# A change to a kernel

A Trainium2 kernel in Tile. Each change is traced through the code before it is run; then its result is given, and at the end why.

## The inputs

From the reference program:

~~~python
D_MODEL = 2048
BATCH = 1
SEQ = 256
DEPTH = 2
N_MEM = 256
EPS = 1e-6
DN_QK_HEADS = 16
DN_V_HEADS = 32
DN_HEAD_DIM = 128
DN_QK_WIDTH = DN_QK_HEADS * DN_HEAD_DIM
DN_V_WIDTH = DN_V_HEADS * DN_HEAD_DIM
DN_CONV_WIDTH = 5
DN_CHUNK = 64
DN_CONV_CH = 2 * DN_QK_WIDTH + DN_V_WIDTH
POOL_WINDOWS = (2, 4, 8, 16)
POOL_GROUPS = 4
POOL_WIDTH = DN_V_WIDTH
POOL_GROUP_WIDTH = POOL_WIDTH // POOL_GROUPS
XA_HEADS = 4
XA_HEAD_DIM = D_MODEL // 4
XA_WIDTH = XA_HEADS * XA_HEAD_DIM
INNER = POOL_WIDTH + XA_WIDTH
POOL_IN = POOL_WIDTH + XA_WIDTH + INNER
DN_IN = DN_CONV_CH + XA_WIDTH + INNER + 4 * DN_V_HEADS
N_POOL_LAYERS = (DEPTH + 1) // 2
N_DN_LAYERS = DEPTH // 2
kernel_name = "hybrid_pool_deltanet_memxattn_encoder"
_drawn_inputs = setup_inputs
def setup_inputs(seed: int = 0) -> dict:
    key = jax.random.key(seed)
    ks = jax.random.split(key, 16)
    f32 = jnp.float32
    nrm = lambda k, shape, fan_in: jax.random.normal(k, shape, f32) * (fan_in ** -0.5)
    x = jax.random.normal(ks[0], (BATCH, SEQ, D_MODEL), f32)
    mem = jax.random.normal(ks[1], (BATCH, N_MEM, D_MODEL), f32)
    norm_w = 1.0 + 0.05 * jax.random.normal(ks[2], (DEPTH, D_MODEL), f32)
    mem_norm_w = 1.0 + 0.05 * jax.random.normal(ks[3], (DEPTH, D_MODEL), f32)
    w_kv_mem = nrm(ks[4], (DEPTH, D_MODEL, 2 * XA_WIDTH), D_MODEL)
    w_out = nrm(ks[5], (DEPTH, INNER, D_MODEL), INNER)
    pool_w_in = nrm(ks[6], (N_POOL_LAYERS, D_MODEL, POOL_IN), D_MODEL)
    pool_w_group = nrm(ks[7], (N_POOL_LAYERS, POOL_GROUPS, POOL_GROUP_WIDTH, POOL_GROUP_WIDTH), POOL_GROUP_WIDTH)
    pool_scale = 1.0 + 0.1 * jax.random.normal(ks[8], (N_POOL_LAYERS, POOL_WIDTH), f32)
    dn_w_in = nrm(ks[9], (N_DN_LAYERS, D_MODEL, DN_IN), D_MODEL)
    dn_conv_w = nrm(ks[10], (N_DN_LAYERS, DN_CONV_WIDTH, DN_CONV_CH), DN_CONV_WIDTH)
    dn_a_log = jnp.log(jax.random.uniform(ks[11], (N_DN_LAYERS, 2, DN_V_HEADS), f32, minval=1.0, maxval=16.0))
    dt = jnp.exp(jax.random.uniform(ks[12], (N_DN_LAYERS, 2, DN_V_HEADS), f32,
                                    minval=float(np.log(1e-3)), maxval=float(np.log(1e-1))))
    dn_dt_bias = dt + jnp.log(-jnp.expm1(-dt))
    dn_norm_w = 1.0 + 0.05 * jax.random.normal(ks[13], (N_DN_LAYERS, DN_HEAD_DIM), f32)
    final_norm_w = 1.0 + 0.05 * jax.random.normal(ks[14], (D_MODEL,), f32)
    return {'x': x, 'mem': mem, 'norm_w': norm_w, 'mem_norm_w': mem_norm_w, 'w_kv_mem': w_kv_mem,
            'w_out': w_out, 'pool_w_in': pool_w_in, 'pool_w_group': pool_w_group, 'pool_scale': pool_scale,
            'dn_w_in': dn_w_in, 'dn_conv_w': dn_conv_w, 'dn_a_log': dn_a_log, 'dn_dt_bias': dn_dt_bias,
            'dn_norm_w': dn_norm_w, 'final_norm_w': final_norm_w}
def setup_inputs(seed=0):
    import zlib
    import numpy as np
    out = dict(_drawn_inputs(seed))
    spreads = {}
    factors = {'mem_norm_w': 8.0, 'dn_norm_w': 8.103}
    for name, (base, spread) in spreads.items():
        noise = np.random.default_rng([zlib.crc32(name.encode()), seed]).standard_normal(out[name].shape)
        drawn = base * np.exp(spread * noise) if base else spread * noise
        out[name] = jnp.asarray(drawn.astype(out[name].dtype))
    for name, factor in factors.items():
        out[name] = (out[name] * factor).astype(out[name].dtype)
    return out
~~~

## The kernel

This version passes the check below. Parts that the changes do not touch are left out, as marked.

~~~python
from contextlib import ExitStack
import numpy as np
import concourse.bass as bass
import concourse.tile as tile
from concourse import mybir
from concourse._compat import with_exitstack
F32 = mybir.dt.float32
F32R = mybir.dt.float32r
I32 = mybir.dt.int32
AF = mybir.ActivationFunctionType
ALU = mybir.AluOpType
AX = mybir.AxisListType
PSUM = bass.MemoryType.PSUM
P = 128
S = 256
D = 2048
KT = D // P
EPS = 1e-6
HC = 8
WINDOWS = (2, 4, 8, 16)
XA_SCALE = 512 ** -0.5
DN_SCALE = 128 ** -0.5
W_RAW_BUFS = 4
W_SPLIT_BUFS = 3
PS_DENSE = 3
PS_CHAIN = 3
# ... lines 27 to 33 stand in the diff
P_NORM = 600
US = 1300.0
Y_CONV = 9.0
Y_INV = 14.2
Y_STEP = 1.0
Y_UA = 1.8
Y_ATT = 2.24
Y_FAC = 5.08
Y_ROW = 0.86
Y_VT = 15.61
Y_LEV0 = 2.0
Y_INV_LAST = 15.8
Y_FIN = 1.0
Y_LEV1 = 2.28
# ... lines 48 to 52 left out
SM_NW, SM_MW, SM_FW, SM_PS, SM_CW, SM_DN, SM_AL, SM_DT = 0, 32, 64, 80, 112, 432, 433, 434
SM_W = 435
CS_ID, CS_SEL, CS_ONE, CS_MASK = 0, 128, 192, 194
CS_KEEP, CS_W = 194, 450
class Flag:
    def __init__(self):
        self.at = None
    def set(self, at):
        self.at = at
# ... lines 62 to 66 left out
class Flow:
    def __init__(self):
        self.now, self.tasks, self.jobs, self.active = 0.0, [], [], None
    def add_job(self, body, ids, flags):
        self.jobs.append((body, ids, flags))
    def spawn(self, gen):
        self.tasks.append([gen, self.now, None])
    def _when(self, task):
        if task[2] is not None:
            return None if task[2].at is None else max(task[1], task[2].at)
# ... lines 77 to 87 left out
    def run(self, left):
        while True:
            due = [(self._when(t), t) for t in self.tasks]
            due = [(w, t) for w, t in due if w is not None]
# ... lines 92 to 95 left out
            if self.active is None and len(self.jobs) > left:
                at = [f.at for f in self.jobs[0][2]]
                if None not in at:
                    if max(at, default=0) <= self.now:
                        body, ids, _ = self.jobs.pop(0)
                        self.active = body(ids)
                    else:
                        due.append((max(at), None))
            if self.active is not None:
                if next(self.active, self) is self:
                    self.active = None
                continue
            if not due:
                break
            self.now = min(w for w, _ in due)
        assert len(self.jobs) == left, "a job waits for what never comes"
@with_exitstack
def trunk_kernel(
# ... lines 114 to 119 stand in the diff
    wv_d: bass.AP,
    wo0_d: bass.AP,
    wo1_d: bass.AP,
    pw_d: bass.AP,
    pg_d: bass.AP,
    dw_d: bass.AP,
    cst_d: bass.AP,
# ... lines 127 to 132 stand in the diff
    V, A, T = nc.vector, nc.scalar, nc.tensor
    flow = Flow()
    keep = ctx.enter_context(tc.tile_pool(name="keep", bufs=1))
    work = ctx.enter_context(tc.tile_pool(name="work", bufs=2))
    act = ctx.enter_context(tc.tile_pool(name="act", bufs=1, side="right"))
    psd = ctx.enter_context(tc.tile_pool(name="psd", bufs=PS_DENSE, space=PSUM))
    psa = ctx.enter_context(tc.tile_pool(name="psa", bufs=PS_CHAIN, space=PSUM))
# ... lines 140 to 146 stand in the diff
        t = psa.tile([P, 512], F32, tag="a", name="pa")
        return t[:, 0:n]
    def mm(out, lhsT, rhs, start=True, stop=True):
        n = 1
        for d in rhs.shape[1:]:
            n *= d
        if rhs.dtype == F32R:
            flow.now += n / 2.4 if n >= 256 else n * 1.7
        elif lhsT.shape[0] == P:
            flow.now += 4 * n / 2.4 + 4
        else:
            flow.now += 2 * n / 2.4 + 4
        T.matmul(out, lhsT=lhsT, rhs=rhs, start=start, stop=stop)
    def transpose(out, in_, idn):
        flow.now += 220
        T.transpose(out, in_, idn)
    warm = keep.tile([P, 1], F32, name="warm")
    V.memset(warm, 0.0)
    small = keep.tile([P, SM_W], F32, name="small")
    A.dma_start(out=small[:, 0:SM_FW], in_=small_d[:, 0:SM_FW])
    A.activation(out=warm, in_=warm, func=AF.Exp)
    cst = keep.tile([P, CS_KEEP], F32, name="cst")
# ... lines 169 to 176 stand in the diff
            src, shape = units[len(fetched)]
# ... lines 178 to 192 stand in the diff
    def take(i):
        stage(i + W_SPLIT_BUFS)
        fetch(i + W_SPLIT_BUFS + W_RAW_BUFS)
        w, staged[i] = staged[i], None
        return w
    def add_job(srcs, shape, body, *flags):
        first = len(units)
        units.extend((a, shape) for a in srcs)
        flow.add_job(body, [first + i for i in range(len(srcs))], flags)
    KSHAPE = [P, HC, P]
    def dense(srcs, rhs, post, *flags):
        def body(ids):
            ps = psd.tile([P, 512], F32, tag="d", name="pd")[:, 0:S]
            n = len(ids) * HC
            xs = rhs()
            for h, i in enumerate(ids):
                wh, wl = take(i)
                for kk in range(HC):
                    k = h * HC + kk
                    xh, xl = xs[k][:, 0, :], xs[k][:, 1, :]
                    mm(ps, wh[:, kk, :], xh, k == 0, False)
                    mm(ps, wh[:, kk, :], xl, False, False)
                    mm(ps, wl[:, kk, :], xh, False, k == n - 1)
                    if kk % SLICE == SLICE - 1 and k < n - 1:
                        yield
            post(ps)
        add_job(srcs, KSHAPE, body, *flags)
    def split_to(dst, src):
        A.copy(out=dst[:, 0, :], in_=src)
        V.tensor_tensor(out=dst[:, 1, :], in0=src, in1=dst[:, 0, :].bitcast(F32), op=ALU.subtract)
    def rsqrt(v, n):
        t = wt([P, 16], I32, "nt", 2)[:, 0:n]
        y = wt([P, 16], F32, "ny", 3)[:, 0:n]
        u = wt([P, 16], F32, "nu", 2)[:, 0:n]
        V.tensor_scalar(out=t, in0=v.bitcast(I32), scalar1=1, scalar2=None, op0=ALU.logical_shift_right)
        V.tensor_scalar(
            out=y.bitcast(I32), in0=t, scalar1=0x5F3759DF, scalar2=-1, op0=ALU.subtract, op1=ALU.mult
        )
        for _ in range(3):
            V.tensor_tensor(out=u, in0=y, in1=y, op=ALU.mult)
            V.scalar_tensor_tensor(out=u, in0=u, scalar=-0.5, in1=v, op0=ALU.mult, op1=ALU.mult)
            V.scalar_tensor_tensor(out=y, in0=u, scalar=1.5, in1=y, op0=ALU.add, op1=ALU.mult)
        return y
    def square_acc(acc, src, first):
        if first:
            A.activation(out=acc, in_=src, func=AF.Square)
        else:
            sq = wt([P, S], F32, "sq", SQ_BUFS)
            A.activation(out=sq, in_=src, func=AF.Square)
            V.tensor_tensor(out=acc, in0=acc, in1=sq, op=ALU.add)
    def row_of(cols, n=2):
        ps = pa(n * P)
        for j in range(n):
            mm(ps[:, j * P : (j + 1) * P], cols[:, j : j + 1].to_broadcast([P, P]), ident)
        return ps
    def col_sum(src):
        ps = pa(2)
        for j in range(2):
            mm(ps[:, j : j + 1], src[:, j * P : (j + 1) * P], ones)
        return ps
    def norm_row(acc):
        ps = col_sum(acc)
        v = wt([P, 16], F32, "nv", 2)[:, 0:2]
        V.tensor_scalar(out=v, in0=ps, scalar1=1.0 / D, scalar2=EPS, op0=ALU.mult, op1=ALU.add)
        r = rsqrt(v, 2)
        yield 3.0
        ps = row_of(r)
        row = wt([P, S], F32, "row", 1)
# ... lines 261 to 276 stand in the diff
        if layer == 0:
            tiles = []
            for c in range(8):
                fetch(c + 1 if c < W_RAW_BUFS else W_RAW_BUFS)
                mt = xt(F32)
                nc.sync.dma_start(out=mt, in_=mem_d[:, 2 * c : 2 * c + 2, :])
                tiles.append(mt)
            for c in range(8):
                if c < W_SPLIT_BUFS:
                    stage(c + 1)
                mem_split(layer, 2 * c, tiles[c])
            return tiles
        for c in range(8):
            mt = xt(F32)
            nc.gpsimd.dma_start(out=mt, in_=mem_d[:, 2 * c : 2 * c + 2, :])
            mem_split(layer, 2 * c, mt)
            yield 0.8
    ms = [None] * KT
    def mem_split(layer, k0, mt):
        for i in range(2):
            k = k0 + i
            w = small[:, SM_MW + layer * KT + k : SM_MW + layer * KT + k + 1]
            t = mr.tile([P, 2, S], F32R, tag="ms", name="ms", bufs=KT)
            A.activation(out=t[:, 0, :], in_=mt[:, i, :], func=AF.Copy, scale=w)
            V.scalar_tensor_tensor(
                out=t[:, 1, :], in0=mt[:, i, :], scalar=w, in1=t[:, 0, :].bitcast(F32),
                op0=ALU.mult, op1=ALU.subtract,
            )
            ms[k] = t
    rmem = {}
    def mem_stats(tiles, done):
        acc = wt([P, S], F32, "acc", 1)
        for c in range(8):
            for i in range(2):
                square_acc(acc, tiles[c][:, i, :], c + i == 0)
            yield 2.5
        yield 4.0
        r, row = yield from norm_row(acc)
        rc = keep.tile([P, 2], F32, name="rmem")
        V.tensor_copy(out=rc, in_=r)
        rw = mp.tile([P, S], F32, name="rwmem")
        V.tensor_copy(out=rw, in_=row)
        rmem["col"], rmem["row"] = rc, rw
        done.set(flow.now)
    kv = {}
    def mem_kv(layer, ready, stats):
        def start():
            if ("k", layer) not in kv:
                kv["k", layer] = mp.tile([P, KT, S], F32, tag="memk", name="memk", bufs=1)
                kv["v", layer] = mp.tile([P, 2, D], F32, tag="memv", name="memv", bufs=1)
        for c in range(4):
            def body(ids, c=c):
                pss = [psd.tile([P, 512], F32, tag="d", name="pd") for _ in range(2)]
                for kp, i in enumerate(ids):
                    wh, wl = take(i)
                    for kk in range(2):
                        k = kp * 2 + kk
                        for mt in range(2):
                            mh = ms[k][:, 0, mt * P : (mt + 1) * P]
                            ml = ms[k][:, 1, mt * P : (mt + 1) * P]
                            mm(pss[mt], mh, wh[:, kk, :], k == 0, False)
                            mm(pss[mt], mh, wl[:, kk, :], False, False)
                            mm(pss[mt], ml, wh[:, kk, :], False, k == KT - 1)
                        if k < KT - 1:
                            yield
                start()
                for mt in range(2):
                    A.copy(out=kv["v", layer][:, mt, c * 512 : (c + 1) * 512], in_=pss[mt])
            add_job([wv_d[layer, c, kp] for kp in range(8)], [P, 2, 512], body, ready)
        for ct in range(KT):
            def post(ps, ct=ct):
                start()
                V.tensor_tensor(out=kv["k", layer][:, ct, :], in0=ps, in1=rmem["row"], op=ALU.mult)
            dense([wk_d[layer, ct, h] for h in range(2)], lambda: ms, post, stats)
    def gate_of(ps):
        th = wt([P, S], F32, "th", 2)
        A.activation(out=th, in_=ps, func=AF.Tanh, scale=0.5)
        g = wt([P, S], F32, "gt", 5)
        V.scalar_tensor_tensor(out=g, in0=th, scalar=1.0, in1=ps, op0=ALU.add, op1=ALU.mult)
        return g
# ... lines 357 to 399 stand in the diff
        sc = pa(512).rearrange("p (s m) -> p s m", s=2)
        for st in range(2):
            for kk in range(4):
                mm(sc[:, st, :], q[kk][:, st * P : (st + 1) * P], kT[:, 4 * h + kk, :], kk == 0, kk == 3)
        mx = wt([P, 2], F32, "mx", 2)
        V.tensor_reduce(out=mx, in_=sc, axis=AX.X, op=ALU.max)
        nb = wt([P, 2], F32, "nb", 2)
        V.tensor_scalar(out=nb, in0=mx, scalar1=-XA_SCALE, scalar2=None, op0=ALU.mult)
        p = mr.tile([P, 2, S], F32, tag="ms", name="xp", bufs=KT)
        sm = wt([P, 2], F32, "smx", 2)
        for st in range(2):
            A.activation(
                out=p[:, st, :], in_=sc[:, st, :], func=AF.Exp, bias=nb[:, st : st + 1], scale=XA_SCALE,
                accum_out=sm[:, st : st + 1],
            )
        rs = wt([P, 2], F32, "rs", 2)
        V.reciprocal(out=rs, in_=sm)
        V.tensor_scalar(out=rs, in0=rs, scalar1=0.5, scalar2=None, op0=ALU.mult)
# ... lines 418 to 422 left out
        pt = pa(512).rearrange("p (m s) -> p m s", m=2)
        for mt in range(2):
            for st in range(2):
                transpose(pt[:, mt, st * P : (st + 1) * P], p[:, st, mt * P : (mt + 1) * P], ident)
        t = mr.tile([P, 2, S], F32, tag="ms", name="xpt", bufs=KT)
        for mt in range(2):
            A.activation(out=t[:, mt, :], in_=pt[:, mt, :], func=AF.Copy, scale=rmem["col"][:, mt : mt + 1])
        pT[h] = t
        done.set(flow.now + 1500)
    def attention(layer, wsrc, ct_q, ct_g, xready, kvready):
        pT = [None] * 4
        soft = [Flag() for _ in range(4)]
        yflag = [Flag() for _ in range(4)]
        ys = [[None] * 4 for _ in range(4)]
        def q_jobs(h):
            q = [None] * 4
            def mk(kk):
                def post(ps):
                    if kk % 2 == 0:
                        q2 = mr.tile([P, 2, S], F32, tag="ms", name="xq", bufs=KT)
                        q[kk], q[kk + 1] = q2[:, 0, :], q2[:, 1, :]
                    A.copy(out=q[kk], in_=ps)
                    if kk == 3:
                        flow.spawn(softmax_chain(layer, h, q, pT, soft[h]))
                return post
            for kk in range(4):
                dense([wsrc[ct_q + 4 * h + kk, i] for i in range(2)], get_xs, mk(kk), xready, kvready)
        def g_jobs(h):
            for kk in range(4):
                def post(ps, kk=kk):
                    ct = 4 * h + kk
                    g = gate_of(ps)
                    po = pa(S)
                    for mt in range(2):
                        mm(po, kv["v", layer][:, mt, ct * P : (ct + 1) * P], pT[h][:, mt, :], mt == 0, mt == 1)
                    yf = wt([P, S], F32, "yf", 2)
                    V.tensor_tensor(out=yf, in0=g, in1=po, op=ALU.mult)
                    ys[h][kk] = new_y()
                    split_to(ys[h][kk], yf)
                    if kk == 3:
                        yflag[h].set(flow.now + 2500)
                dense([wsrc[ct_g + 4 * h + kk, i] for i in range(2)], get_xs, post, soft[h])
        return q_jobs, g_jobs, ys, yflag
    mp_cm = tc.tile_pool(name="mp", bufs=1)
    mp = mp_cm.__enter__()
    mr_cm = tc.tile_pool(name="mr", bufs=1, side="right")
    mr = mr_cm.__enter__()
    mem_ready, mem_done, x_ready, kv_ready = Flag(), Flag(), Flag(), Flag()
    def start_up():
        tiles = yield from mem_tiles(0)
        mem_ready.set(0)
        yield 16.0
        nc.sync.dma_start(out=cst, in_=cst_d[:, 0:CS_KEEP])
        nc.sync.dma_start(out=small[:, SM_FW:SM_W], in_=small_d[:, SM_FW:SM_W])
        yield from mem_stats(tiles, mem_done)
        for c in range(4):
            nc.sync.dma_start(out=xT[:, 4 * c : 4 * c + 4, :], in_=x_d[:, 4 * c : 4 * c + 4, :])
        acc = wt([P, S], F32, "acc", 1)
        for k in range(KT):
            square_acc(acc, xT[:, k, :], k == 0)
# ... lines 483 to 490 stand in the diff
    q_jobs, g_jobs, ys, yf_ = attention(0, pw_d, 32, 80, x_ready, kv_ready)
    ub = []
    for i in range(2):
        u = mp.tile([P, S + 16], F32, tag=f"ub{i}", name=f"ub{i}")
        nc.gpsimd.memset(u[:, 0:8], 0.0)
        nc.gpsimd.memset(u[:, S + 8 : S + 16], 0.0)
        ub.append(u)
    cnts = {}
    pooled = [[None] * 8 for _ in range(4)]
    pflag = [Flag() for _ in range(4)]
    scale_h = keep.tile([P, 32], F32, name="scale_h")
    def u_jobs(g):
        for c in range(8):
            def post(ps, c=c):
                if c == 0:
                    cnts[g] = mr.tile([P, S], F32, tag="ms", name="cnt", bufs=KT)
                    nc.gpsimd.dma_start(out=cnts[g], in_=cnt_d[:, g, :])
                    if g == 0:
                        V.tensor_scalar(
                            out=scale_h, in0=small[:, SM_PS : SM_PS + 32], scalar1=0.5, scalar2=None, op0=ALU.mult
# ... lines 511 to 513 left out
                src, n = u, S + 16
                for lv in range(g + 1):
                    step = 1 << lv
                    n -= step
                    dst = mr.tile([P, S + 16], F32, tag="ms", name="pacc", bufs=KT)
                    V.tensor_tensor(out=dst[:, 0:n], in0=src[:, 0:n], in1=src[:, step : step + n], op=ALU.add)
                    src = dst
                off = 8 - WINDOWS[g] // 2
                m = wt([P, S], F32, "xn", SQ_BUFS)
                V.tensor_tensor(out=m, in0=src[:, off : off + S], in1=cnts[g], op=ALU.mult)
                V.tensor_tensor(out=m, in0=m, in1=u[:, 8 : S + 8], op=ALU.subtract)
                t = mr.tile([P, 2, S], F32R, tag="ms", name="ms", bufs=KT)
# ... lines 526 to 530 left out
    py = [[None] * 8 for _ in range(4)]
    pyflag = [Flag() for _ in range(4)]
    def mix_jobs(g):
# ... lines 534 to 538 left out
        def mix_job(c):
            def post(ps):
                ct = 8 * g + c
                yf = wt([P, S], F32, "yf", 2)
# ... lines 543 to 547 left out
                if c == 7:
                    pyflag[g].set(flow.now + 2500)
# ... lines 550 to 559 left out
    g_jobs(1)
    q_jobs(3)
    out_piece(wo0_d[4], Cat(ys[0], ys[1]), 8, yf_[1])
    g_jobs(2)
    g_jobs(3)
    u_jobs(0)
    out_piece(wo0_d[5], Cat(ys[2], ys[3]), 8, yf_[3])
    mix_jobs(0)
    u_jobs(1)
    out_piece(wo0_d[0], py[0], 8, pyflag[0])
    mix_jobs(1)
    u_jobs(2)
    out_piece(wo0_d[1], py[1], 8, pyflag[1])
    mix_jobs(2)
# ... lines 574 to 584 stand in the diff
        yield pyflag[3]
# ... lines 586 to 593 stand in the diff
    q_jobs, g_jobs, ys, yf_ = attention(1, dw_d, 64, 112, x_ready1, kv_ready)
    identr = keep.tile([P, P], F32R, name="identr")
    selr = keep.tile([P, 64], F32R, name="selr")
    maskr = keep.tile([P, 2, P], F32R, name="maskr")
    cwh = small[:, SM_CW : SM_CW + 320].rearrange("p (c k) -> p c k", k=5)
    nwh = keep.tile([P, 1], F32, name="nwh")
    fsel = keep.tile([P, 4], F32R, name="fsel")
    rows = keep.tile([P, 384], F32R, name="rows")
    ngc = keep.tile([P, 2, 64], F32, name="ngc")
    beta = keep.tile([P, 2, 64], F32, name="beta")
    dn_ready = Flag()
    def decay_post(ps):
        flow.spawn(decay_chain(ps))
    def decay_chain(ps):
        mask = mr.tile([P, 2, P], F32, tag="ms", name="mask", bufs=KT)
        nc.gpsimd.dma_start(out=mask, in_=cst_d[:, CS_MASK:CS_W].rearrange("p (d m) -> p d m", d=2))
        V.tensor_copy(out=identr, in_=ident)
        V.tensor_copy(out=selr, in_=cst[:, CS_SEL : CS_SEL + 64])
        V.tensor_tensor(
            out=fsel, in0=cst[:, CS_SEL : CS_SEL + 4], in1=cst[:, CS_SEL + 32 : CS_SEL + 36], op=ALU.add
        )
        V.tensor_copy(out=maskr, in_=mask)
# ... lines 616 to 618 left out
        V.tensor_scalar(out=nwh, in0=small[:, SM_DN : SM_DN + 1], scalar1=0.5, scalar2=None, op0=ALU.mult)
        def mt(shape, name):
            return mr.tile(shape, F32, tag="ms", name=name, bufs=KT)
        cum = [[mt([P, 384], "cum") for _ in range(2)] for _ in range(2)]
        for d in range(2):
            for j in range(2):
                nc.gpsimd.dma_start(out=cum[d][j], in_=cum_d[:, d, j, :])
        gb = mt([P, S], "gb")
        ax = mt([64, S], "ax")
        dtb = small[0:64, SM_DT : SM_DT + 1]
        V.tensor_scalar(out=ax, in0=ps[0:64], scalar1=dtb, scalar2=None, op0=ALU.add)
        A.activation(out=gb[64:128], in_=ps[64:128], func=AF.Exp, scale=-1.0)
        e = mt([64, S], "e")
        A.activation(out=e, in_=ax, func=AF.Abs)
        A.activation(out=e, in_=e, func=AF.Exp, scale=-1.0)
        den = mt([64, S], "den")
        V.tensor_scalar(out=den, in0=e, scalar1=2.0, scalar2=None, op0=ALU.add)
        V.reciprocal(out=den, in_=den)
        V.tensor_tensor(out=e, in0=e, in1=den, op=ALU.mult)
        V.tensor_tensor(out=den, in0=e, in1=e, op=ALU.mult)
        pl = mt([64, S], "plog")
        V.tensor_scalar(out=pl, in0=den, scalar1=2.0 / 19, scalar2=None, op0=ALU.mult)
        for n in range(17, 1, -2):
            V.scalar_tensor_tensor(out=pl, in0=pl, scalar=2.0 / n, in1=den, op0=ALU.add, op1=ALU.mult)
        V.scalar_tensor_tensor(out=pl, in0=pl, scalar=2.0, in1=e, op0=ALU.add, op1=ALU.mult)
        V.scalar_tensor_tensor(out=pl, in0=ax, scalar=0.0, in1=pl, op0=ALU.max, op1=ALU.add)
        nea = mt([64, 1], "nea")
        A.activation(out=nea, in_=small[0:64, SM_AL : SM_AL + 1], func=AF.Exp)
        V.tensor_scalar(out=gb[0:64], in0=pl, scalar1=nea, scalar2=-1.0, op0=ALU.mult, op1=ALU.mult)
        V.tensor_scalar(out=gb[64:128], in0=gb[64:128], scalar1=1.0, scalar2=None, op0=ALU.add)
        V.reciprocal(out=gb[64:128], in_=gb[64:128])
# ... lines 650 to 654 left out
        V.tensor_copy(out=gT, in_=tps[:, :, 0:64])
        V.tensor_copy(out=beta, in_=tps[:, :, 64:128])
# ... lines 657 to 662 left out
        A.copy(out=rowf, in_=rps[0:64])
        A.copy(out=rows[0:64], in_=rowf)
        V.tensor_tensor(out=rows[64:128], in0=rowf, in1=rows[0:64].bitcast(F32), op=ALU.subtract)
# ... lines 666 to 669 left out
        A.mul(out=ngc, in_=cps, mul=-1.0)
# ... lines 671 to 692 left out
    y_done = [Flag() for _ in range(8)]
    o_done = [Flag() for _ in range(8)]
    cu, tts, gpool = [], [], []
# ... lines 696 to 698 left out
        A.copy(out=u[:, 2 : S + 2], in_=ps)
        A.activation(out=a, in_=ps, func=AF.Copy, scale=cwh[:, ct, 2:3])
# ... lines 701 to 705 left out
        A.activation(out=th, in_=a, func=AF.Tanh)
        V.scalar_tensor_tensor(out=out, in0=th, scalar=1.0, in1=a, op0=ALU.add, op1=ALU.mult)
    def kq_jobs(g, *flags):
        vn = {}
        def mk(n):
# ... lines 711 to 720 left out
            def post(ps):
                t = gpool[0].tile([P, S], F32, tag="kq", name="kq", bufs=4)
                conv_silu(ps, ct, n, t)
                sq = wt([P, S], F32, "sq", SQ_BUFS)
# ... lines 725 to 734 left out
        V.tensor_tensor(out=rk2.rearrange("p i j -> p (i j)"), in0=r[:, 0:4], in1=r[:, 0:4], op=ALU.mult)
        irk = wt([P, 4], F32, "irk", 2)
        V.tensor_tensor(out=irk, in0=r[:, 0:4], in1=vf[:, 0:4], op=ALU.mult)
# ... lines 738 to 751 left out
    def v_jobs(g, *flags):
        def mk(n):
            i, h = n // 2, n % 2
            def chain(vc):
# ... lines 756 to 760 left out
                for j in range(2):
                    A.activation(
                        out=v_tiles[g][i][:, h, j, :], in_=ps[:, j, :], func=AF.Copy,
                        scale=irk[:, 2 * i + j : 2 * i + j + 1],
# ... lines 765 to 769 left out
                    v_tiles[g][i] = gpool[0].tile([P, 2, 2, P], F32, tag="vo", name="vt", bufs=6)
# ... lines 771 to 792 left out
    def group_chain(g):
        gp = gpool[0]
# ... lines 795 to 800 left out
        Ti = gp.tile([P, 32, 16], F32, tag="i2", name="Ti", bufs=CHAIN_BUFS)
# ... lines 802 to 808 left out
        for i in range(2):
            kk = gram(i, kq[i])
# ... lines 811 to 861 left out
        Dg = gp.tile([P, 2, 8, 32], F32, tag="i2", name="Dg", bufs=CHAIN_BUFS)
# ... lines 863 to 871 left out
        for j in range(31):
            n, c = 31 - j, j // 2 + 1
            tmp = gp.tile([P, 144], F32, tag="itmp", name="itmp", bufs=2)
# ... lines 875 to 884 left out
        N = gp.tile([P, 16, 32], F32, tag="i2", name="N", bufs=CHAIN_BUFS)
# ... lines 886 to 888 left out
        NT = gp.tile([P, 16, 32], F32, tag="i2", name="NT", bufs=CHAIN_BUFS)
        V.transpose(out=NT, in_=N)
# ... lines 891 to 894 left out
        for q in range(4):
# ... lines 896 to 899 left out
            src = N4[qs, :, 0:4, :] if q < 2 else NT4[qs, :, 4:8, :]
# ... lines 901 to 915 left out
        V.tensor_copy(out=Pq, in_=pps)
# ... lines 917 to 937 left out
        A.mul(out=TT4[qb(1), :, :, 0:32], in_=tps[qb(1)], mul=-1.0)
        V.tensor_scalar(out=TT4[qb(2), :, :, 32:64], in0=tps[qb(2)], scalar1=-1.0, scalar2=None, op0=ALU.mult)
        yield Y_LEV1
        lo, hi = slice(0, 64), slice(64, 128)
# ... lines 942 to 946 left out
        PP = gp.tile([P, 2, 4, 64], F32, tag="i2", name="PP", bufs=CHAIN_BUFS)
        A.copy(out=PP, in_=pps)
# ... lines 949 to 954 left out
        A.mul(out=U[lo, 0:2, 0:4, hi], in_=zps[lo], mul=-1.0)
        V.tensor_scalar(out=U[hi, 0:2, 4:8, lo], in0=zps[hi], scalar1=-1.0, scalar2=None, op0=ALU.mult)
# ... lines 957 to 962 left out
        live = list(half)
# ... lines 964 to 972 left out
    def norm_chain(g, os, so, crq):
        c2 = wt([P, 2, 2], F32, "c2", 2)
        crqf = crq.rearrange("p i j -> p (i j)")
        c2f = c2.rearrange("p i j -> p (i j)")
        V.scalar_tensor_tensor(out=c2f, in0=crqf, scalar=1.0 / P, in1=crqf, op0=ALU.mult, op1=ALU.mult)
# ... lines 978 to 983 left out
        V.tensor_scalar(out=sf, in0=sf, scalar1=EPS, scalar2=None, op0=ALU.add)
# ... lines 985 to 991 left out
        V.tensor_copy(out=fhi, in_=fo)
        V.tensor_copy(out=fv[:, :, 0, 0:4], in_=fhi.bitcast(F32))
        V.tensor_tensor(out=fv[:, :, 1, 0:4], in0=fo, in1=fhi.bitcast(F32), op=ALU.subtract)
# ... lines 995 to 1002 left out
        for i in range(2):
            fr = pa(2 * S).rearrange("p (h s) -> p h s", h=2)
# ... lines 1005 to 1018 left out
    def solve_pair(i, g, U, Ap, vs, os, so):
        gp = gpool[0]
        def bank():
            return pa(512).rearrange("p (h j c) -> p h j c", h=2, j=2)
        zp = bank()
        for h in range(2):
            for d in range(2):
                mm(zp[:, h, d, :], U[:, 0, 4 * d + 2 * i + h, :], vs[i][:, h, d, :])
        za = gp.tile([P, 2, 2, P], F32, tag="i2", name="za", bufs=CHAIN_BUFS)
        A.copy(out=za, in_=zp)
        yield Y_SOLVE
        zp = bank()
        for h in range(2):
            for d in range(2):
                mm(zp[:, h, 1 - d, :], U[:, 2, 4 * d + 2 * i + h, :], za[:, h, d, :])
        rb = gp.tile([P, 2, 2, P], F32, tag="i2", name="rb", bufs=CHAIN_BUFS)
        V.tensor_tensor(out=rb, in0=vs[i], in1=zp, op=ALU.subtract)
        yield Y_SOLVE
        zp = bank()
        for h in range(2):
            for d in range(2):
                mm(zp[:, h, 1 - d, :], U[:, 1, 4 * d + 2 * i + h, :], rb[:, h, 1 - d, :])
        zb = gp.tile([P, 2, 2, P], F32, tag="i2", name="zb", bufs=CHAIN_BUFS)
        A.copy(out=zb, in_=zp)
        yield Y_SOLVE
        op = pa(512).rearrange("p (h s) -> p h s", h=2)
        for h in range(2):
            f, b = 2 * i + h, 4 + 2 * i + h
            mm(op[:, h, :], za[:, h, 0, :], Ap[:, f, 0:256], True, False)
            mm(op[:, h, P:S], zb[:, h, 1, :], Ap[:, f, 256:384], False, False)
            mm(op[:, h, P:S], za[:, h, 1, :], Ap[:, b, 0:128], False, False)
            mm(op[:, h, 0:P], za[:, h, 1, :], Ap[:, b, 128:256], False, False)
            mm(op[:, h, 0:P], zb[:, h, 0, :], Ap[:, b, 256:384], False, True)
        ot = gp.tile([P, 2, S], F32, tag="vo", name="ot", bufs=6)
        A.copy(out=ot, in_=op)
        os.append(ot)
        sq = gp.tile([P, 2, S], F32, tag="i2", name="osq", bufs=CHAIN_BUFS)
        A.activation(out=sq, in_=ot, func=AF.Square)
        yield Y_SQ
        for h in range(2):
            ps = col_sum(sq[:, h, :])
# ... lines 1060 to 1079 stand in the diff
    def next_out():
        src, y, ready, done = outs.pop(0)
        out_piece(src, y, 4, ready, done=done)
    for g in range(8):
        gate_jobs(g, *([y_done[g - 1]] if g else []))
        next_out()
        if g < 7:
            kq_jobs(g + 1, ua_done[g])
            v_jobs(g + 1, *([y_done[g - 1]] if g else []))
    while outs:
        next_out()
    out_piece(wo1_d[7], y_tiles[7], 4, y_done[7], acc=acc2, done=fin)
    engines = ENGINES
    with tc.manual_schedule(engines=engines):
        flow.run(len(flow.jobs) - n_first)
    mr_cm.__exit__(None, None, None)
    mp_cm.__exit__(None, None, None)
    gp = ctx.enter_context(tc.tile_pool(name="gp", bufs=1))
    gpool.append(gp)
    for i in range(3):
        c = gp.tile([P, S + 4], F32, tag=f"cu{i}", name=f"cu{i}")
        nc.gpsimd.memset(c[:, 0:2], 0.0)
        nc.gpsimd.memset(c[:, S + 2 : S + 4], 0.0)
        cu.append(c)
    fcol = gp.tile([P, 128], F32, name="fcol")
    nc.gpsimd.memset(fcol, 0.0)
    fhi = gp.tile([P, 2, 4], F32R, name="fhi")
    frow = gp.tile([P, S], F32R, name="frow")
    nc.gpsimd.memset(frow.bitcast(F32), 0.0)
    for i in range(2):
        t = gp.tile([P, 8, 64], F32, tag=f"tt{i}", name=f"tt{i}")
        nc.gpsimd.memset(t, 0.0)
        tts.append(t)
    def chains():
        for g in range(8):
# ... lines 1115 to 1144 stand in the diff
    cst[:, CS_ID : CS_ID + P] = np.eye(P)
    cst[i, CS_SEL + i % 64] = 1.0
    cst[:, CS_MASK : CS_MASK + P] = np.where(i[:, None] > i[None, :], -1e30, 0.0)
    cst[:, CS_MASK + P : CS_MASK + 2 * P] = np.where(i[:, None] < i[None, :], -1e30, 0.0)
    t0 = np.zeros((P, 32, 16), np.float32)
    for p in range(P):
        e = (p % 32) // 16
        for c in range(16):
            t0[p, 2 * c + e, c] = 1.0
    cst[:, CS_ONE : CS_ONE + 2] = 1.0
    t = np.arange(S)
    cnt = np.zeros((P, 4, S), np.float32)
    for g, w in enumerate(WINDOWS):
        cnt[:, g, :] = 1.0 / (np.minimum(t + w // 2, S) - np.maximum(t - w // 2, 0)).astype(np.float32)
    def fwd(tok, mid):
        r = np.zeros(S)
# ... lines 1161 to 1165 left out
    def bwd(tok, mid):
        r = np.zeros(S)
# ... lines 1168 to 1172 left out
    a, b = np.arange(P), np.arange(P, S)
    cum = np.zeros((2, S, 384), np.float32)
    cum[0] = np.stack([fwd(n, 64) for n in a] + [fwd(n, 64) for n in b] + [fwd(n, 192) for n in b], 1)
    cum[1] = np.stack([bwd(n, 192) for n in b] + [bwd(n, 192) for n in a] + [bwd(n, 64) for n in a], 1)
    cum = cum.reshape(2, 2, P, 384).transpose(2, 0, 1, 3)
    return cst, t0.reshape(P, 512), cnt, cum
def _layouts(inp):
    f = {k: np.asarray(v) for k, v in inp.items()}
    def cols(w):
        return w.reshape(-1, P).T
    small = np.zeros((P, SM_W), np.float32)
    small[:, SM_NW : SM_NW + 32] = cols(f["norm_w"])
    small[:, SM_MW : SM_MW + 32] = cols(f["mem_norm_w"])
    small[:, SM_FW : SM_FW + 16] = cols(f["final_norm_w"])
    small[:, SM_PS : SM_PS + 32] = cols(f["pool_scale"])
    small[:, SM_CW : SM_CW + 320] = f["dn_conv_w"][0].reshape(5, 64, P).transpose(2, 1, 0).reshape(P, 320)
    small[:, SM_DN] = f["dn_norm_w"][0]
    small[0:64, SM_AL] = f["dn_a_log"].reshape(64)
    small[0:64, SM_DT] = f["dn_dt_bias"].reshape(64)
    def wtiles(w):
        n = w.shape[1] // P
        h = w.shape[0] // (HC * P)
        return w.reshape(h, HC, P, n, P).transpose(3, 0, 2, 1, 4)
    def tok(x):
        return x[0].T.reshape(KT, P, S).transpose(1, 0, 2)
    dw = f["dn_w_in"][0]
    n = dw.shape[1] - 128
    dw = np.concatenate([dw[:, :n], dw[:, n + 64 :], dw[:, n : n + 64]], axis=1)
    kv = f["w_kv_mem"]
# ... lines 1202 to 1213 stand in the diff
        "cst": cst,
        "t0": t0,
        "cnt": cnt,
        "cum": cum,
    }
def kernel(**inputs):
    import concourse.bacc as _bacc
    from concourse.bass_utils import run_bass_kernel_spmd as _run
    nc = _bacc.Bacc("TRN2", target_bir_lowering=False, num_devices=1)
    laid = _layouts(inputs)
    arrays, args = {}, []
    for name in _INS:
        a = np.ascontiguousarray(laid[name])
        arrays[f"in_{name}_dram"] = a
        args.append(nc.dram_tensor(f"in_{name}_dram", a.shape, mybir.dt.from_np(a.dtype), kind="ExternalInput").ap())
    for i, (shape, dtype) in enumerate(_OUTS):
        dt = mybir.dt.from_np(np.dtype(dtype))
        args.append(nc.dram_tensor(f"out_{i}_dram", shape, dt, kind="ExternalOutput").ap())
    with tile.TileContext(nc) as tc:
# ... lines 1233 to 1236 stand in the diff
~~~

## The check

Each version is built for the chip and then run in the instruction-level simulator with its race detector on. The run must end, and the outputs must be finite and agree with the reference within bounds. A version can fail by a data race, a semaphore race, a deadlock, NaN or inf, wrong values, a read of memory that it has not written, or a refusal by the build. The simulator fills memory that was never written with NaN and refuses most reads of bytes that still belong to an earlier tile. Tile gives a tile its slot at its first write; tiles of one tag take their slots in the order in which the code first writes them, while other ready work may be reordered; a deadlock over slots is found when the kernel is built. The race detector takes semaphore waits and drains, with what follows from them, as order. Queue order serves between TensorE's matmuls and transposes, except in the row-tile case below; on another engine it does not order a compute instruction's write after an earlier compute instruction's read, whatever the distance. It also counts as data races, when nothing orders them, two engines on one PSUM bank and 32-partition quadrant, reads included; two matmuls from different row tiles of one tiling mode into one bank and quadrant; and two Pool instructions in which different Q7 cores both read or both write the same 16 partitions, the cores being counted from each operand's start partition. A wait on an engine's compute instruction covers its earlier compute instructions. Most reads of SBUF or PSUM bytes last written under another tensor's name are refused, padding included.

## Change 1, to the kernel above

~~~diff
--- before.py
+++ after.py
@@ -27,7 +27,8 @@
 CHAIN_BUFS = 6
 SQ_BUFS = 3
 SLICE = 2
-A_PAD = 104
+K_PAD = 24
+W_PAD = 48
 P_STAGE = 600
 P_UA = 600
 P_INV = 600
@@ -114,6 +115,7 @@
     ctx: ExitStack,
     tc: tile.TileContext,
     x_d: bass.AP,
+    xr_d: bass.AP,
     mem_d: bass.AP,
     small_d: bass.AP,
     wk_d: bass.AP,
@@ -127,6 +129,7 @@
     t0_d: bass.AP,
     cnt_d: bass.AP,
     cum_d: bass.AP,
+    fw_d: bass.AP,
     out_d: bass.AP,
 ):
     nc = tc.nc
@@ -140,7 +143,6 @@
     psk = ctx.enter_context(tc.tile_pool(name="psk", bufs=2, space=PSUM))
     def wt(shape, dt, tag, bufs):
         return work.tile(shape, dt, tag=tag, name=tag, bufs=bufs)
-    act.tile([P, A_PAD], F32, name="apad")
     def xt(dt):
         return act.tile([P, 2, S], dt, tag="xs", name="xs", bufs=KT)
     def pa(n):
@@ -169,8 +171,10 @@
     ident = cst[:, CS_ID : CS_ID + P]
     ones = cst[:, CS_ONE : CS_ONE + 1]
     xT = keep.tile([P, KT, S], F32, name="xT")
+    x = xT.rearrange("p k s -> p (k s)").rearrange("p (t d) -> p t d", t=2)
     epsc = keep.tile([P, 1], F32, name="epsc")
     nc.gpsimd.memset(epsc, EPS)
+    nc.gpsimd.memset(keep.tile([P, K_PAD], F32, name="kpad"), 0.0)
     units, fetched, staged = [], [], []
     def fetch(n):
         while len(fetched) < min(n, len(units)):
@@ -178,15 +182,19 @@
             raw = wt(shape, F32, "wr", W_RAW_BUFS)
             nc.sync.dma_start(out=raw, in_=src)
             fetched.append(raw)
+    def split_tile(shape, tag):
+        at = 0 if shape[2] == P else W_PAD
+        t = wt([P, HC * P + W_PAD], F32R, tag, W_SPLIT_BUFS)
+        return t[:, at : at + HC * P].rearrange("p (k c) -> p k c", c=shape[2])
     def stage(n):
         while len(staged) < min(n, len(units)):
             i = len(staged)
             fetch(i + 1)
             raw, shape = fetched[i], units[i][1]
             with tc.high_priority(offset=P_STAGE):
-                hi = wt(shape, F32R, "wh", W_SPLIT_BUFS)
+                hi = split_tile(shape, "wh")
                 A.copy(out=hi, in_=raw)
-                lo = wt(shape, F32R, "wl", W_SPLIT_BUFS)
+                lo = split_tile(shape, "wl")
                 V.tensor_tensor(out=lo, in0=raw, in1=hi.bitcast(F32), op=ALU.subtract)
             staged.append((hi, lo))
             fetched[i] = None
@@ -261,16 +269,38 @@
         A.copy(out=row, in_=ps)
         return r, row
     xs = [None] * KT
-    def split_x(layer, row):
+    def split_x(row):
         for k in range(KT):
             xn = wt([P, S], F32, "xn", SQ_BUFS)
             V.scalar_tensor_tensor(
-                out=xn, in0=xT[:, k, :], scalar=small[:, SM_NW + layer * KT + k : SM_NW + layer * KT + k + 1],
+                out=xn, in0=xT[:, k, :], scalar=small[:, SM_NW + k : SM_NW + k + 1],
                 in1=row, op0=ALU.mult, op1=ALU.mult,
             )
             xs[k] = xt(F32R)
             split_to(xs[k], xn)
             yield 0.7
+    def turn_x(r):
+        xns = []
+        for n in range(KT + 2):
+            if n < KT:
+                xn = wt([P, 2, P], F32, "xn", SQ_BUFS)
+                V.tensor_tensor(
+                    out=xn, in0=x[:, :, n * P : (n + 1) * P], in1=r[:, :, None].to_broadcast([P, 2, P]), op=ALU.mult
+                )
+                xns.append(xn)
+            if n >= 2:
+                k = n - 2
+                ps = pa(S)
+                for t in range(2):
+                    transpose(ps[:, t * P : (t + 1) * P], xns[k][:, t, :], ident)
+                w = small[:, SM_NW + KT + k : SM_NW + KT + k + 1]
+                xs[k] = xt(F32R)
+                A.activation(out=xs[k][:, 0, :], in_=ps, func=AF.Copy, scale=w)
+                V.scalar_tensor_tensor(
+                    out=xs[k][:, 1, :], in0=ps, scalar=w, in1=xs[k][:, 0, :].bitcast(F32),
+                    op0=ALU.mult, op1=ALU.subtract,
+                )
+            yield 0.9
     def get_xs():
         return xs
     def mem_tiles(layer):
@@ -357,43 +387,33 @@
     def new_y(last=False):
         return xt(F32R) if last else act.tile([P, 2, S], F32R, tag="y", name="y", bufs=12)
     def out_piece(src, ys, nk, *flags, acc=None, done=None):
-        per = HC // nk
-        for c2 in range(KT // 2):
-            def body(ids, c2=c2):
-                last = acc is not None and c2 == KT // 2 - 1
-                apart = last or acc is not None and c2 == 0
-                pss = [psd.tile([P, 2, S], F32, tag="d", name="pd") for _ in range(1 + apart)]
-                early = nk - nk // 4 if apart and not last else nk
-                steps = [(i, k) for i in range(2) for k in range(early)]
-                steps += [(i, k) for i in range(2) for k in range(early, nk)]
-                w = {}
-                for n, (i, k) in enumerate(steps):
-                    u, po = i // per, pss[i if apart else 0][:, i, :]
-                    if u not in w:
-                        w[u] = take(ids[u])
-                    wh, wl = w[u]
-                    kk = k if per == 1 else i * nk + k
-                    yh, yl = ys[k][:, 0, :], ys[k][:, 1, :]
-                    mm(po, wh[:, kk, :], yh, k == 0, False)
-                    mm(po, wh[:, kk, :], yl, False, False)
-                    mm(po, wl[:, kk, :], yh, False, k == nk - 1)
-                    if apart and k == nk - 1:
-                        xv = xT[:, 2 * c2 + i, :]
-                        V.tensor_tensor(out=xv, in0=xv, in1=po, op=ALU.add)
-                        if acc is not None:
-                            acc(2 * c2 + i)
-                    if n % SLICE == SLICE - 1 and n < 2 * nk - 1:
-                        yield
-                if not apart:
-                    xv = xT[:, 2 * c2 : 2 * c2 + 2, :]
-                    V.tensor_tensor(out=xv, in0=xv, in1=pss[0], op=ALU.add)
-                    if acc is not None:
-                        for i in range(2):
-                            acc(2 * c2 + i)
-                if c2 == KT // 2 - 1 and done is not None:
+        for c in range(4):
+            def body(ids, c=c):
+                pss = [psd.tile([P, 512], F32, tag="d", name="pd") for _ in range(2)]
+                for kp, i in enumerate(ids):
+                    wh, wl = take(i)
+                    for t in range(2):
+                        for kk in range(2):
+                            k = 2 * kp + kk
+                            yh = ys[k][:, 0, t * P : (t + 1) * P]
+                            yl = ys[k][:, 1, t * P : (t + 1) * P]
+                            mm(pss[t], yh, wh[:, kk, :], k == 0, False)
+                            mm(pss[t], yh, wl[:, kk, :], False, False)
+                            mm(pss[t], yl, wh[:, kk, :], False, k == nk - 1)
+                            if k == nk - 1:
+                                xv = x[:, t, c * 512 : (c + 1) * 512]
+                                V.tensor_tensor(out=xv, in0=xv, in1=pss[t], op=ALU.add)
+                                if acc is not None:
+                                    acc(t, c)
+                            if k < nk - 1 or t == 0:
+                                yield
+                if c == 3 and done is not None:
                     done.set(flow.now + 2000)
-            n = 2 // per
-            add_job([src[c2 * n + i] for i in range(n)], KSHAPE, body, *flags)
+            add_job([src[c, i] for i in range(nk // 2)], [P, 2, 512], body, *flags)
+    def sum_squares(ss, t, c, tmp):
+        A.activation(
+            out=tmp, in_=x[:, t, c * 512 : (c + 1) * 512], func=AF.Square, accum_out=ss[:, t, c : c + 1]
+        )
     def softmax_chain(layer, h, q, pT, done):
         yield 0.6
         kT = kv["k", layer]
@@ -483,8 +503,10 @@
             yield 2.0
         yield 4.0
         _, row = yield from norm_row(acc)
-        yield from split_x(0, row)
+        yield from split_x(row)
         x_ready.set(flow.now + 500)
+        for t in range(2):
+            nc.gpsimd.dma_start(out=x[:, t, :], in_=xr_d[:, t, :])
     kv_ready.set(0)
     mem_kv(0, mem_ready, mem_done)
     flow.spawn(start_up())
@@ -574,11 +596,9 @@
     u_jobs(3)
     out_piece(wo0_d[2], py[2], 8, pyflag[2])
     mix_jobs(3)
-    accs = {}
-    def acc1(k):
-        if k == 0:
-            accs[1] = wt([P, S], F32, "acc", 1)
-        square_acc(accs[1], xT[:, k, :], k == 0)
+    ss = keep.tile([P, 2, 4], F32, name="ss")
+    def acc1(t, c):
+        sum_squares(ss, t, c, mr.tile([P, 512], F32, tag="ms", name="xsq", bufs=KT))
     x_done, mem_ready1, x_ready1 = Flag(), Flag(), Flag()
     out_piece(wo0_d[3], py[3], 8, pyflag[3], acc=acc1, done=x_done)
     def mid():
@@ -586,8 +606,12 @@
         yield from mem_tiles(1)
         mem_ready1.set(flow.now + 500)
         yield x_done
-        _, row = yield from norm_row(accs[1])
-        yield from split_x(1, row)
+        v = wt([P, 16], F32, "nv", 2)[:, 0:2]
+        V.tensor_reduce(out=v, in_=ss, axis=AX.X, op=ALU.add)
+        V.tensor_scalar(out=v, in0=v, scalar1=1.0 / D, scalar2=EPS, op0=ALU.mult, op1=ALU.add)
+        r = rsqrt(v, 2)
+        yield 3.0
+        yield from turn_x(r)
         x_ready1.set(flow.now + 500)
     flow.spawn(mid())
     mem_kv(1, mem_ready1, mem_done)
@@ -1060,20 +1084,17 @@
             V.tensor_copy(out=so[:, 2 * i + h, :], in_=ps)
     kq_jobs(0, dn_ready)
     v_jobs(0)
-    accf = []
-    def acc2(k):
-        if k == 0:
-            accf.append(wt([P, S], F32, "acc", 1))
-        if k < KT - 2:
-            square_acc(accf[0], xT[:, k, :], k == 0)
-        else:
-            accf.append(wt([P, S], F32, "sq", SQ_BUFS))
-            A.activation(out=accf[-1], in_=xT[:, k, :], func=AF.Square)
-        if k < KT - 2:
-            weigh(k)
-    def weigh(k):
-        w = small[:, SM_FW + k : SM_FW + k + 1]
-        A.activation(out=xT[:, k, :], in_=xT[:, k, :], func=AF.Copy, scale=w)
+    fws = []
+    def load_fw():
+        yield y_done[7]
+        for c in range(4):
+            fw = xt(F32).rearrange("p a s -> p (a s)")
+            nc.gpsimd.dma_start(out=fw, in_=fw_d[:, c * 512 : (c + 1) * 512])
+            fws.append(fw)
+    def acc2(t, c):
+        sum_squares(ss, t, c, gpool[0].tile([P, 512], F32, tag="i2", name="xsq", bufs=CHAIN_BUFS))
+        xv = x[:, t, c * 512 : (c + 1) * 512]
+        V.tensor_tensor(out=xv, in0=xv, in1=fws[c], op=ALU.mult)
     fin = Flag()
     outs = [(wo1_d[8 + h], ys[h], yf_[h], None) for h in range(1, 4)]
     outs += [(wo1_d[g], y_tiles[g], y_done[g], o_done[g]) for g in range(7)]
@@ -1115,30 +1136,27 @@
             yield from urgent(group_chain(g), None)
     def finish():
         yield fin
-        ps = [pa(1) for _ in range(2)]
-        for i, sq in enumerate(accf):
-            for j in range(2):
-                mm(ps[j], sq[:, j * P : (j + 1) * P], ones, i == 0, i == 2)
         r = wt([P, 2], F32, "fr", 1)
-        for j in range(2):
-            A.activation(out=r[:, j : j + 1], in_=ps[j], func=AF.Sqrt, bias=epsc, scale=1.0 / D)
+        V.tensor_reduce(out=r, in_=ss, axis=AX.X, op=ALU.add)
+        A.activation(out=r, in_=r, func=AF.Sqrt, bias=epsc, scale=1.0 / D)
         V.reciprocal(out=r, in_=r)
-        for k in (KT - 2, KT - 1):
-            weigh(k)
-        yield Y_FIN
-        row = row_of(r)
-        for c in range(8):
-            o = gp.tile([P, 2, S], F32, tag="vo", name="o", bufs=6)
-            V.tensor_tensor(
-                out=o, in0=xT[:, 2 * c : 2 * c + 2, :], in1=row[:, None, :].to_broadcast([P, 2, S]), op=ALU.mult
-            )
-            (nc.sync if c % 2 == 0 else nc.scalar).dma_start(out=out_d[:, 2 * c : 2 * c + 2, :], in_=o)
+        for c in range(4):
+            for t in range(2):
+                o = gp.tile([P, 512], F32, tag="vo", name="o", bufs=6)
+                xv = x[:, t, c * 512 : (c + 1) * 512]
+                if (c + t) % 2 == 0:
+                    V.tensor_scalar(out=o, in0=xv, scalar1=r[:, t : t + 1], scalar2=None, op0=ALU.mult)
+                    nc.sync.dma_start(out=out_d[:, t, c * 512 : (c + 1) * 512], in_=o)
+                else:
+                    A.activation(out=o, in_=xv, func=AF.Copy, scale=r[:, t : t + 1])
+                    nc.scalar.dma_start(out=out_d[:, t, c * 512 : (c + 1) * 512], in_=o)
     flow.spawn(chains())
+    flow.spawn(load_fw())
     flow.spawn(finish())
     with tc.manual_schedule(engines=engines):
         flow.run(0)
-_INS = ["x", "mem", "small", "wk", "wv", "wo0", "wo1", "pw", "pg", "dw", "cst", "t0", "cnt", "cum"]
-_OUTS = [((P, KT, S), "float32")]
+_INS = ["x", "xr", "mem", "small", "wk", "wv", "wo0", "wo1", "pw", "pg", "dw", "cst", "t0", "cnt", "cum", "fw"]
+_OUTS = [((P, 2, D), "float32")]
 def _constants():
     cst = np.zeros((P, CS_W), np.float32)
     i = np.arange(P)
@@ -1202,12 +1220,14 @@
     cst, t0, cnt, cum = _constants()
     return {
         "x": tok(f["x"]),
+        "xr": f["x"][0].reshape(2, P, D).transpose(1, 0, 2),
+        "fw": np.broadcast_to(f["final_norm_w"], (P, D)),
         "mem": tok(f["mem"]),
         "small": small,
         "wk": np.stack([wtiles(kv[i][:, :D]) for i in range(2)]),
         "wv": kv[:, :, D:].reshape(2, 8, 2, P, 4, 512).transpose(0, 4, 1, 3, 2, 5),
-        "wo0": f["w_out"][0].reshape(6, HC, P, KT, P).transpose(0, 3, 2, 1, 4),
-        "wo1": f["w_out"][1].reshape(12, 4, P, KT // 2, 2, P).transpose(0, 3, 2, 4, 1, 5).reshape(12, KT // 2, P, HC, P),
+        "wo0": f["w_out"][0].reshape(6, 4, 2, P, 4, 512).transpose(0, 4, 1, 3, 2, 5),
+        "wo1": f["w_out"][1].reshape(12, 2, 2, P, 4, 512).transpose(0, 4, 1, 3, 2, 5),
         "pw": wtiles(f["pool_w_in"][0]),
         "pg": f["pool_w_group"][0].reshape(4, HC, P, 8, P).transpose(0, 3, 2, 1, 4),
         "dw": wtiles(dw),
@@ -1233,4 +1253,4 @@
         trunk_kernel(tc, *args)
     r = _run(nc, [arrays], core_ids=[0])
     o = r.results[0]["out_0_dram"]
-    return np.ascontiguousarray(o.transpose(2, 1, 0).reshape(1, S, D))
+    return np.ascontiguousarray(o.transpose(1, 0, 2).reshape(1, S, D))
~~~

### Trace

1. The hunks, in order.
 - Constants: `A_PAD` out, `K_PAD`, `W_PAD` in.
 - Signature: `xr_d` and `fw_d`, two new inputs.
 - `apad` removed from `act`.
 - `x`, a [P, 2, 2048] view of `xT`, and `kpad` (96 bytes, memset on Pool).
 - `split_tile`: tags `wh`/`wl` become [P, 1072], with data at 0 or 48.
 - `split_x` serves layer 0 only. `turn_x` (tags `xn`, `xs`, PSUM `a`) serves layer 1.
 - `out_piece`: tokens on partitions, two `d` banks per 512 columns, V adds into `x`. `sum_squares` uses `accum_out`.
 - `start_up`: two Pool DMAs reload `x`.
 - `acc1`: an `xsq` tile of tag `ms` per call, and `ss` in `keep`. `mid` reduces `ss`, then runs `turn_x`.
 - `load_fw`, `acc2` (tag `i2`), `finish`, `_OUTS`, and the layouts of `wo0`, `wo1`, `xr`, `fw` and the result.

2. Weight layout. `wo0` is 6 pieces of 1024 rows, as 4 pairs, 2, P; after the transpose it is [6, c, kp, P, kk, 512]. `src[c, i]` for i in 0..3 gives [P, 2, 512], and k = 2*kp+kk runs 0..7. `wo1` has 2 pairs for nk = 4. Row k*128+p meets partition p of `ys[k]`. The shapes agree.

3. `out_piece` arithmetic. The stationary operand `yh` is [P, 128] and the moving `wh[:, kk, :]` is [P, 512], so the output is [128 tokens, 512] in one 2 KiB bank. Start falls at k == 0 and stop on the third matmul of k == nk-1. Each t has its own bank, so one group's `first_mm` clears nothing of the other's. Good.

4. `split_tile`. The width is 1072 words. With at = 48 the data is 48..1071, and with at = 0 it is 0..1023. `A.copy(out=hi...)` writes precisely the range that the matmuls and `hi.bitcast(F32)` read, so the pad is never read.

5. Space. `wh`/`wl` grow by 6*192 = 1152 bytes; `kpad` 96 and `ss` 32 come in; `apad` (416) goes. Net growth is 864 bytes per partition. Printed tiles for the phase with `mp` and `mr`: keep about 23.7 KB, act 57,344, work about 60.5 KB, mr 32,768, mp 35,968; roughly 210,300 bytes against about 212,800. Tags in omitted lines prevent a closed total, so this stays a small open risk.

6. Reload of `x`. Do the DMAs overwrite `xT` before `split_x` has read it? They are traced after the last `split_x` read, on the same bytes, so Tile's dependency tracking makes them wait. The first `out_piece` needs `yf_[1]`, hence `x_ready`, and no yield stands between `x_ready.set` and the DMAs, so the adds into `x` are traced later. Closed.

7. `turn_x`. `xn` has 3 slots. At n = 2 the third is taken and tile 0 is consumed; at n = 3 the fourth waits only for tile 0's transposes, already traced; at n = 16, 17 nothing new is taken. `r[:, t]` is per token, matching partition = token. After transposition the channel is on partitions and `SM_NW + KT + k` is the right column. Values are right.

8. `ss`. Each (t, c) column is written by one `accum_out`, and both reductions read all 8 columns, giving [P, 2]. Values are fine.

9. `acc1` and tag `ms`. `mr.tile([P, 512], F32, tag="ms", name="xsq", bufs=KT)` takes one of 16 slots. Who holds the slots then? `mid` does `yield pyflag[3]`, then `mem_tiles(1)`, and `mem_split` takes `mr.tile([P, 2, S], F32R, tag="ms", name="ms", bufs=KT)` twice in each of 8 trips: all 16 slots. The readers are the jobs of `mem_kv(1, mem_ready1, mem_done)`, queued after `out_piece(wo0_d[3], ...)`. Its 16 K-side jobs read every `ms[k]` up to the last.

10. Which comes first in the code's order? Both `mid` and that `out_piece` wake on `pyflag[3]`. The trips of `mem_tiles(1)` are 0.8 apart; with `US = 1300.0` read as ns per unit (the conversion is in omitted lines), the last `ms` is due about 7.3 us later at the earliest. In `out_piece` a matmul of 512 costs 213 ns in `mm`; one c has 4*2*2*3 = 48, about 10.2 us, so `acc1(0, 0)` comes near 9.6 us, and c = 1, 2, 3 near 20, 31 and 41 us. So the 16 `ms` tiles are written before most of the 8 `xsq` tiles are asked for. Even if the c = 0 pair came earlier, the other six would find no free slot.

11. So `xsq` waits for an `ms` tile to be released, that is, for the K-side jobs of `mem_kv(1)` to read it last. Could this be only a delay, with ACT's stage copies going ahead of the Square? The list `ENGINES` is not printed, so ACT's order alone does not decide it. PE is followed next.

12. `done.set(flow.now + 2000)` fires at c == 3 in traced time, whether or not the Squares can run. `mid` then emits the reduction of `ss`, `yield 3.0` and `turn_x`, whose `transpose(...)` calls fall over about 26 us. Meanwhile the flow is in the V-side jobs of `mem_kv(1)`: 4 jobs of 96 matmuls at 213 ns, about 82 us. The transposes therefore stand on PE before the K-side jobs.

13. The cycle: transposes wait on `xn`, `xn` on `r`, `r` on `ss`, `ss` on all 8 Squares, the later Squares on a slot of tag `ms`, and that slot on the K-side matmuls, which stand behind the transposes on PE. MATMULs start and complete in program order, as the Trainium skill says on its TensorE page. The escape would need the transposes moved behind about 160 us of matmuls, whereas `tc.manual_schedule` wraps the flow that places them. The removed code squared into `wt(..., "sq", SQ_BUFS)`, a tag with no such holder.

14. Remaining places. `acc2` takes `i2` from `gpool`; the solve tiles of the last group have all their readers traced before `y_done[7]`, so slots come free. `load_fw` takes 4 `xs` slots after `y_done[7]`, and `fws[c]` must be traced before `acc2`; the last `out_piece` needs `y_done[7]` too and reaches `acc2` only after its matmuls. `finish` reads `x` after the multiplications by `fws`, and `o` is 2048 bytes like `vo`. The output transpose (1, 0, 2) restores token order.

15. Weighing. Values, shapes and order hold. Space is tight but unproven. The slot cycle on tag `ms` follows from printed lines, provided PE keeps the flow's order. The forecast is a deadlock over slots, found at the build.

Verdict before the run: it deadlocks (chance of passing: 14 in 100).

### Result

The version deadlocked.

~~~text
DeadlockException: Deadlock detected!
Tile xsq_11539 (needed by I-11540, InstActivation from kernel.py::414) is waiting for a slot of tag 'ms' of pool 'mr' (bufs=16); all of that tag's slots are held by ms_11399, ms_11402, ms_11421, ms_11424, ms_11435, ms_11438, ms_11455, ms_11458, ms_11469, ms_11472, ms_11489, ms_11492, ms_11503, ms_11506, ms_11526, ms_11529.
Tile wh_11918 (needed by I-11919, InstTensorCopy from kernel.py::196) is waiting for a slot of tag 'wh' (without tag= or offset=, a tile's tag is its name) of pool 'work' (bufs=3); all of that tag's slots are held by wh_11836, wh_11856, wh_11884.
Tile wr_11922 (needed by I-11923, InstDMACopy from kernel.py::183) is waiting for a slot of tag 'wr' (without tag= or offset=, a tile's tag is its name) of pool 'work' (bufs=4); all of that tag's slots are held by wr_11822, wr_11840, wr_11860, wr_11888.
If the tiles on a line above must be live at the same time, raise bufs= for their tag or give some of them another tag.
  line 1252, in kernel: with tile.TileContext(nc) as tc:
~~~

## Trying a fix

Steps 9 to 13 found it: `xsq_11539`, the Square's scratch from `acc1`, waits on tag `ms`, whose 16 slots hold `ms_11399` to `ms_11529`; `wh` and `wr` are stuck behind. The scratch needs a tag whose holders' readers come earlier: `xs`, 2048 bytes, costs no space.

~~~diff
--- before.py
+++ after.py
@@ -599,5 +599,5 @@
     ss = keep.tile([P, 2, 4], F32, name="ss")
     def acc1(t, c):
-        sum_squares(ss, t, c, mr.tile([P, 512], F32, tag="ms", name="xsq", bufs=KT))
+        sum_squares(ss, t, c, xt(F32).rearrange("p a s -> p (a s)"))
     x_done, mem_ready1, x_ready1 = Flag(), Flag(), Flag()
     out_piece(wo0_d[3], py[3], 8, pyflag[3], acc=acc1, done=x_done)
~~~

Layer 0's `xs` tiles have their last readers in `u_jobs(3)`, and the 8 tiles of `mem_tiles(1)` are read by splits traced along with them, so no slot waits for K-side matmuls. `turn_x` takes its 16 slots after the Squares. The bytes stay as they were. Open are the tight total of step 5, and a fault in `load_fw`, `acc2` or left-out users of `xs` and `i2` that the deadlock hid. Chance of passing: 82 in 100.

The patched version passed the check.

The pass confirms the cause: with the scratch on `xs` the build orders everything and the outputs agree. The patched version was not run on a chip. The patch cures the fault for the check, takes back no part of the change and needs no space. The Squares now share 16 slots with `mem_tiles(1)` and `turn_x`. The try placed the last readers of layer 0's `xs` tiles in `u_jobs(3)`. The `dense` calls that would show this stand in left-out lines, in `mix_jobs` as well, so the exact job is not shown; the pass shows only that those slots come free. The scratch of `acc2` on `i2` needs no mending, since it passed as it stands.

## Why change 1 failed

The message gives the rule: a tile waits while every slot of its tag is held, and a build in which such waits cannot end is refused. So where other tiles hold every slot of a tag, a scratch tile of that tag can get a slot only if at least one of those tiles can be released without its readers waiting for that scratch, through data, slots or engine order.

Before the change the squares of this phase went to `acc` and `sq` of the pool `work`. Those tiles are read by the next additions and by the column sum, and never by a job of `mem_kv(1, mem_ready1, mem_done)`. The message does not name the edge that closes the ring. It is likely the `turn_x` transposes on the TensorE, or engine order behind the waiting Square.

On a chip. The build stops while the instructions are being ordered, so no program exists and nothing reaches a chip.

The trace in hindsight. The forecast was right. Steps 9 to 11 decided it, and the result bears them out.

One number in step 10 is off: 42 of the 48 matmuls of c = 0 precede `acc1(0, 0)`, which puts it near 9.0 us, not 9.6. The later `xsq` tiles still come after the last `ms`, so for them the order stands. Step 10 took `US = 1300.0` as ns, its conversion being left out; the listed holders confirm that `ms` tiles held all 16 slots when `xsq_11539` waited.

Step 13 says that the removed code squared into `sq`; for k = 0 it squared straight into `acc`, a tag that is equally free of such a holder. The ring that steps 12 and 13 close through the transposes is likely only, since the message does not show that edge. Step 5 could not total the space; the patched version built and passed without touching a size, so it fits. The same run bears out step 14 on `acc2`, `load_fw` and `finish`.

To carry over. When a change takes a scratch tile from a tag whose slots other tiles may all hold at that point, check that at least one of those tiles can be released without its readers waiting, through data, slots or engine order, for the instruction that needs the scratch tile.
